# A change to a kernel

A Trainium2 kernel in raw Bass. Each change is traced through the code before it is run; then its result is given, and at the end why.

## The inputs

From the reference program:

~~~python
D_MODEL = 2048
BATCH = 1
SEQ = 256
DEPTH = 1
N_HEADS = 16
QK_NOPE_DIM = 128
QK_ROPE_DIM = 64
QK_HEAD_DIM = QK_NOPE_DIM + QK_ROPE_DIM
V_HEAD_DIM = 128
Q_LORA_RANK = 512
KV_LORA_RANK = 512
ROPE_THETA = 10000.0
Q_BLOCK = 128
POOL_WINDOWS = (2, 4, 8, 16)
POOL_GROUPS = 4
POOL_GROUP_DIM = D_MODEL // 8
POOL_WIDTH = POOL_GROUPS * POOL_GROUP_DIM
N_BRANCHES = 2
D_FF = (8 * D_MODEL + 3 * 256 - 1) // (3 * 256) * 256
EPS = 1e-6
IN_SPLITS = (Q_LORA_RANK, KV_LORA_RANK, QK_ROPE_DIM, POOL_WIDTH, N_BRANCHES * D_MODEL)
D_IN = sum(IN_SPLITS)
CHUNK = 64
SB_HEADS = 8
SB_HEAD_DIM = 128
SB_WIDTH = SB_HEADS * SB_HEAD_DIM
SGU_GROUPS = 8
SGU_GROUP_DIM = 128
SGU_WIDTH = SGU_GROUPS * SGU_GROUP_DIM
SGU_LEN = 128
D_FF_2 = 4 * D_MODEL
IN_COLS = 3 * SB_WIDTH + 2 * SGU_WIDTH + 2 * D_MODEL
_drawn_inputs = setup_inputs
def setup_inputs(seed=0):
    out = dict(first_inputs(seed))
    for name, value in second_inputs(seed + 1).items():
        if name != "x":
            out[name + "_2"] = value
    return out
def setup_inputs(seed=0):
    import zlib
    import numpy as np
    out = dict(_drawn_inputs(seed))
    spreads = {}
    factors = {'attn_norm_g': 4.413,
     'b_gate': 8.0,
     'q_a_norm_g': 8.0,
     'kv_a_norm_g': 8.0,
     'q_norm_g': 8.0,
     'k_norm_g': 8.0,
     'pool_scale': 14.532,
     'ffn_norm_g': 12.816,
     'g_q_2': 200.0,
     'g_k_2': 200.0,
     'sgu_ln_g_2': 38.384,
     'sgu_ln_b_2': 200.0,
     'b_spatial_2': 31.616,
     'g_mix_2': 5.24,
     'g_ff_2': 8.0}
    for name, (base, spread) in spreads.items():
        noise = np.random.default_rng([zlib.crc32(name.encode()), seed]).standard_normal(out[name].shape)
        drawn = base * np.exp(spread * noise) if base else spread * noise
        out[name] = __import__('jax').numpy.asarray(drawn.astype(out[name].dtype))
    for name, factor in factors.items():
        out[name] = (out[name] * factor).astype(out[name].dtype)
    return out
~~~

## The kernel

This version passes the check below. Parts that the changes do not touch are left out, as marked.

~~~python
import numpy as np
import concourse.bass as bass
from concourse import mybir
F32 = mybir.dt.float32
F32R = mybir.dt.float32r
I32 = mybir.dt.int32
ALU = mybir.AluOpType
ACT = mybir.ActivationFunctionType
AX = mybir.AxisListType
P = 128
TOK = 2
S = TOK * P
D = 2048
KC = D // P
N = 512
EPS = 1e-6
Q_RANK, KV_RANK, ROPE, POOL = 512, 512, 64, 1024
NOPE, VDIM, HEADS = 128, 128, 16
# ... lines 19 to 26 left out
PAIRS = HEADS // 2
SM_SCALE = QK ** -0.5
SB = 1024
SB_HEADS = 8
# ... lines 31 to 38 left out
RAW = 4
SPLIT = 4
LEAD = 4
LO_CREDIT = 2 * RAW
# ... lines 43 to 48 stand in the diff
TWO_PI = 2 * np.pi
PI_1 = 6.28125
# ... lines 51 to 77 left out
class At:
    def __init__(self, name, i=0):
        gran = panel = 0
# ... lines 81 to 91 left out
    def gran(self, p, k=0):
        return self.i * self.per + (self.gran0 + self.starts[p] + k)
    def slot(self, p, k=0):
        return (self.gran0 + self.starts[p] + k) % SPLIT
# ... lines 96 to 103 left out
    def pair(self, p):
        return (self.panel0 + p) % 2
def two_blocks(nc, x, positions, attn_norm_g, w_in, b_gate, q_a_norm_g, w_q_b, kv_a_norm_g, w_kv_b,
# ... lines 107 to 117 left out
    xres = place("xres", [P, TOK, D])
# ... lines 119 to 121 left out
    w_hi = place("w_hi", [P, SPLIT, 2, N], F32R)
    w_lo = place("w_lo", [P, SPLIT, 2, N], F32R)
    mix = place("mix", [P, TOK, 2 * D])
    act_t = place("act_t", [P, KC, S])
    low_at = at_byte[0]
    low_hi = place("low_hi", [P, 8, S], F32R)
    low_lo = place("low_lo", [P, 8, S], F32R)
    qk_t = place("qk_t", [P, 16, S], offset=low_at)
# ... lines 130 to 140 left out
    def part(start, *shape):
        size = int(np.prod(shape))
        ap = arena[:, start:start + size]
        if len(shape) == 2:
            return ap.rearrange("p (a b) -> p a b", a=shape[0])
        if len(shape) == 3:
            return ap.rearrange("p (a b c) -> p a b c", a=shape[0], b=shape[1])
        return ap
# ... lines 149 to 174 left out
    turn_out = part(5120, 4, 4 * TOK, 32)
# ... lines 176 to 178 left out
    turn_t = [turn_out, part(3072, 4, 4 * TOK, 32)]
# ... lines 180 to 182 left out
    vb = part(4096, TOK, SB)
    z_neg = part(0, 384)
# ... lines 185 to 191 stand in the diff
    qk_sq = mix[:, 1, D + 1024:2 * D].rearrange("p (a b) -> p a b", a=TOK)
    ln_g, ln_b = mix[:, 0, 0:SGU], mix[:, 0, SGU:2 * SGU]
    ws_raw = mix[:, 1, 0:1024].rearrange("p (g j) -> p g j", g=GROUPS)
    ws_t = mix[:, 1, 1024:2048].rearrange("p (g i) -> p g i", g=GROUPS)
# ... lines 196 to 198 left out
    cq_rows = mix[:, :, D:D + N]
    ckv_rows = mix[:, :, D + N:D + 2 * N]
    u_rows = mix[:, :, D + 2 * N:2 * D]
    ident = con[:, C_ID:C_ID + P]
    causal = con[:, C_CAUSAL:C_CAUSAL + 384]
    after = con[:, C_AFTER:C_AFTER + P]
# ... lines 205 to 214 left out
    ln_mv, ln_inv = small[:, 40:44], small[:, 44:46]
    ln_stats = small[:, 48:72]
# ... lines 217 to 222 stand in the diff
    lo_ready = sem("lo_ready")
    gran_used = sem("gran_used")
# ... lines 225 to 244 left out
    lhs_ready = sem("lhs_ready")
# ... lines 246 to 252 left out
    low_ready = sem("low_ready")
# ... lines 254 to 271 left out
    av_stored = sem("av_stored")
# ... lines 273 to 278 left out
    moved = sem("moved")
    hid_hi_ready = sem("hid_hi_ready")
    moved_taken = sem("moved_taken")
# ... lines 282 to 293 left out
    log_a = sem("log_a")
# ... lines 295 to 300 stand in the diff
        return ap.rearrange("(t p) n -> p t n", p=P)
    block = nc.Block()
    with block:
        @block.sync
        def _(sp):
            def load(at, p, w, col, row0=0, groups=None):
                kch, n = at.panels[p]
                for g in range(kch // 4) if groups is None else groups:
                    k = 2 * g
                    sp.wait_ge(lo_ready, at.gran(p, k) + 2)
# ... lines 311 to 316 left out
            for b in range(4):
                blk = slice(b * N, (b + 1) * N)
                if b == 0:
                    sp.dma_start(xres[:, 0, blk], x[0, 0:P, blk]).then_inc(x_first, 16)
                    sp.dma_start(xres[:, 1, blk], x[0, P:S, blk]).then_inc(x_loaded[0], 16)
                else:
                    sp.dma_start(xres[:, :, blk], token_rows(x[0])[:, :, blk]).then_inc(x_loaded[b], 16)
                if b < 2:
                    rows = w1[b * 4 * P:(b + 1) * 4 * P, COL_POOL:COL_POOL + N].rearrange("(c p) n -> p c n", p=P)
                    sp.dma_start(raw[:, b, 0:2, :], rows[:, 0:2]).then_inc(raw_first[b], 16)
                    sp.dma_start(raw[:, b, 2:4, :], rows[:, 2:4]).then_inc(raw_loaded[b], 16)
# ... lines 328 to 385 left out
            with sp.Fori(0, NB2 - 2) as i:
                ffn2_block(At("ffn2", i), i)
            ffn2_block(At("ffn2_last"), NB2 - 2)
# ... lines 389 to 399 stand in the diff
                pool.dma_start(dst, row.partition_broadcast(P)).then_inc(loaded[what], 16)
# ... lines 401 to 416 left out
            nc.gpsimd.memset(mix[:, :, D:2 * D], 1.0).then_inc(mix_ones, 1)
# ... lines 418 to 421 left out
            def move(b, first=False, src=turn_in, dst=turn_out):
                pool.wait_ge(flipped, b + 1)
                if not first:
                    pool.wait_ge(moved_taken, b)
                pool.sem_inc(moving, 1)
                for f in range(4):
                    for a in range(4):
                        pool.dma_start(dst[f * 32:(f + 1) * 32, a], src[a * 32:(a + 1) * 32, f]
                                       ).then_inc(moved, 16)
            def move_rows(n):
                pool.wait_ge(row_flipped, n + 1)
                if n >= 2:
                    r, f, kq = BLOCKS[n - 2]
                    pool.wait_ge(lhs_ready, 8 * f + 2 * kq + 2)
# ... lines 436 to 465 left out
        def _(act):
            def hi(at, p, k0, k1, after_panel=None):
                for k in range(k0, k1):
                    width = at.panels[p][1] if after_panel is None else after_panel
                    act.wait_ge(raw_loaded[at.raw_slot(p, k)], at.loads(p, k))
                    act.wait_ge(gran_used, at.gran(p, k) + 1)
                    h = (at.gran0 + at.starts[p] + k) % 2
                    nc.scalar.activation(w_hi[:, at.slot(p, k), :, 0:width],
                                         raw[:, at.raw_slot(p, k), 2 * h:2 * h + 2, 0:width],
                                         ACT.Copy).then_inc(hi_ready, 1)
            def panel_done(at, p):
                act.wait_ge(gran_used, at.end(p) + SPLIT)
# ... lines 478 to 489 left out
            def x_norm(n_roots):
                root(n_roots, x_inv, x_inv)
            def piece(r, p, free=None):
                act.wait_ge(turned, {1: 3, 2: 5, 3: 13, 4: 15, 5: 17}[r] + p)
                if free is not None:
                    act.wait_ge(gran_used, free)
                kq, t = p // 2, p % 2
                nc.scalar.activation(lhs_hi[:, 4 * kq:4 * kq + 4, t * P:(t + 1) * P],
                                     aux[:, p % 4, :].rearrange("p (c t) -> p c t", c=4),
                                     ACT.Copy).then_inc(lhs_hi_ready, 1)
# ... lines 500 to 505 left out
            def first_half(b):
                act.wait_ge(raw_first[b], 16)
                act.wait_ge(gran_used, at.gran(0, 2 * b) + 1)
                nc.scalar.activation(w_hi[:, at.slot(0, 2 * b), :, :], raw[:, b, 0:2, :],
                                     ACT.Copy).then_inc(hi_ready, 1)
            def scaled_pieces(kq):
                for p in (2 * kq, 2 * kq + 1):
                    t = p % 2
                    act.wait_ge(scaled, p + 1)
                    nc.scalar.activation(lhs_hi[:, 4 * kq:4 * kq + 4, t * P:(t + 1) * P],
                                         mix[:, t, kq * N:(kq + 1) * N].rearrange("p (c t) -> p c t", c=4),
                                         ACT.Copy).then_inc(lhs_hi_ready, 1)
            def moved_block(n, kq, free):
                act.wait_ge(row_moved[n % 2], 256 * (n // 2) + 256)
                act.wait_ge(gran_used, free)
                nc.scalar.activation(hid_rows(lhs_hi, 4 * kq), turn_t[n % 2].rearrange("p a n i -> p n a i"),
                                     ACT.Copy).then_inc(lhs_hi_ready, 2)
            def refill(kq):
                nc.scalar.activation(lhs_hi[:, 4 * kq:4 * kq + 4, :], act_t[:, 4 * kq:4 * kq + 4, :],
                                     ACT.Copy).then_inc(lhs_hi_ready, 1)
# ... lines 526 to 537 left out
            act.sem_inc(gran_used, SPLIT)
# ... lines 539 to 604 left out
            def turned_low():
                for q in range(4):
                    act.wait_ge(low_turned, q + 1)
                    c0, t = 4 * (q // 2), q % 2
                    nc.scalar.activation(low_hi[:, c0:c0 + 4, t * P:(t + 1) * P],
                                         aux[:, q, :].rearrange("p (c t) -> p c t", c=4),
                                         ACT.Copy).then_inc(low_hi_ready, 1)
# ... lines 612 to 631 left out
            def attend_d(u):
                act.wait_ge(p_turned, u)
                nc.scalar.activation(p_t, aux[:, 2:4, 0:384], ACT.Copy).then_inc(p_copied, 1)
            def attend_e(u):
                act.wait_ge(av_done, u)
                nc.scalar.activation(act_t[:, bass.ds(u * 2 - 2, 2), :],
                                     aux[:, 0, :].rearrange("p (h t) -> p h t", h=2), ACT.Copy
                                     ).then_inc(av_stored, 1)
# ... lines 640 to 650 left out
            def sub(at, p, u, has_last, last=False):
                if has_last:
# ... lines 653 to 655 left out
                if has_last:
# ... lines 657 to 660 left out
                if has_last:
                    attend_c(u)
# ... lines 663 to 668 stand in the diff
                if has_last:
                    attend_e(u)
# ... lines 671 to 681 stand in the diff
                for s in range(2):
                    sub(At("heads", i), 3 * s, i * 2 + (1 + s), True)
            sub(At("heads_last"), 0, PAIRS - 1, True, True)
            at = At("attn_o")
            attend_a(PAIRS)
            hi(at, 0, 4, 8)
            attend_b(PAIRS)
            hi(at, 0, 8, 10)
            attend_c(PAIRS)
            hi(at, 0, 10, 12)
            attend_d(PAIRS)
# ... lines 693 to 707 left out
            def hid_turn(b, c0=0, first=0):
                act.wait_ge(moved, (b + first) * 256 + 256)
                nc.scalar.activation(hid_rows(low_hi, c0), turn_out.rearrange("p a n i -> p n a i"),
                                     ACT.Copy).then_inc(hid_hi_ready, 1)
# ... lines 712 to 720 left out
            x_norm(11)
            act.wait_ge(x_inv_ready, 2)
            gate_function(at, 0, 0, ACT.Sigmoid, pairs[at.pair(0)][:])
            hi(at, 1, 4, 8)
# ... lines 725 to 732 stand in the diff
                    hi(at, 2 + j, 0, 2)
                hi(at, 5, 2, 4)
                if last:
# ... lines 736 to 755 left out
            def values2(at, p):
                panel_done(at, p)
                for t in range(TOK):
                    nc.scalar.activation(vb[:, t, (p - 8) * N:(p - 7) * N], pairs[at.pair(p)][:, t, :],
                                         ACT.Copy, scale=x_inv[:, t:t + 1])
                act.drain().then_inc(gelu_done, 1)
            def next_key(head):
# ... lines 763 to 768 stand in the diff
            for p in range(1, 10):
                panel_done(at, p - 1)
                src = pairs[at.pair(p - 1)]
                if p <= 4:
                    act.wait_ge(qk2_sq, 2 * p - 1)
                    for t in range(TOK):
                        nc.scalar.activation(qk_sq[:, t, :], src[:, t, :], ACT.Square,
                                             scale=x_inv[:, t:t + 1])
# ... lines 777 to 786 stand in the diff
                        nc.scalar.activation(dst[:, t, (p - 1) % 2 * N:((p - 1) % 2 + 1) * N], src[:, t, :],
                                             ACT.Gelu, scale=x_inv[:, t:t + 1])
                    act.drain().then_inc(gelu_done, 1)
                    if p == 6:
                        act.wait_ge(moved, 256 * (T_WS + 1))
                        nc.scalar.activation(ws_t.rearrange("p g (a i) -> p g a i", a=4),
                                             turn_out.rearrange("p a n i -> p n a i"),
# ... lines 794 to 800 stand in the diff
                    def gated_half(b):
                        act.wait_ge(moved, 256 * (T_US + b + 1))
# ... lines 803 to 812 stand in the diff
                act.wait_ge(z_done, head + 1)
# ... lines 814 to 818 left out
                nc.scalar.activation(v_head, vb[:, :, bass.ds(head * P, P)], ACT.Copy)
                act.drain().then_inc(values_copied, 1)
                hi(at, p, 4, 6)
                if not last:
                    next_key(head + 1)
# ... lines 824 to 826 left out
                if last:
                    for kq in range(3):
                        act.wait_ge(gran_used, at.gran(p, 2 * kq + 2) + SPLIT)
# ... lines 830 to 839 left out
                act.wait_ge(av_done, head + PAIRS + 1)
                nc.scalar.activation(act_t[:, bass.ds(head + 8, 1), :].rearrange("p a t -> p (a t)"),
                                     aux[:, 2, 0:S], ACT.Copy)
                act.drain().then_inc(av_stored, 1)
# ... lines 844 to 858 left out
                hi(at, p, 8, 12)
# ... lines 860 to 867 stand in the diff
                hi(at, 0, 4, 8)
# ... lines 869 to 874 left out
                if last:
# ... lines 876 to 883 left out
        def _(dve):
            v = nc.vector
            def lo(at, p, k0, k1, width=None):
                for k in range(k0, k1):
                    n = at.panels[p][1] if width is None else width
                    h = (at.gran0 + at.starts[p] + k) % 2
                    dve.wait_ge(hi_ready, at.gran(p, k) + 1)
                    v.tensor_tensor(w_lo[:, at.slot(p, k), :, 0:n],
                                    raw[:, at.raw_slot(p, k), 2 * h:2 * h + 2, 0:n],
                                    w_hi[:, at.slot(p, k), :, 0:n].bitcast(F32),
                                    ALU.subtract).then_inc(lo_ready, 1)
            def panel_done(at, p):
                dve.wait_ge(gran_used, at.end(p) + SPLIT)
            def inverse_root(n_roots, dst, src, count, between=None):
                v.tensor_scalar(dst, src, 1.0 / count, EPS, ALU.mult, ALU.add).then_inc(ms_ready, 1)
# ... lines 899 to 903 left out
            def x_norm(n_sums, n_roots):
                dve.wait_ge(sumsq, n_sums + 1)
                v.tensor_reduce(ss[:, 0:2], x_ss, AX.X, ALU.add)
                dve.drain()
                inverse_root(n_roots, x_inv, ss[:, 0:2], D)
                dve.sem_inc(x_inv_ready, 1)
# ... lines 910 to 914 left out
            def pieces(n_hi, kq):
                for p in (2 * kq, 2 * kq + 1):
                    dst = slice(p % 2 * P, (p % 2 + 1) * P)
                    dve.wait_ge(lhs_hi_ready, n_hi + p + 1)
                    v.tensor_tensor(lhs_lo[:, 4 * kq:4 * kq + 4, dst],
                                    aux[:, p % 4, :].rearrange("p (c t) -> p c t", c=4),
                                    lhs_hi[:, 4 * kq:4 * kq + 4, dst].bitcast(F32),
                                    ALU.subtract).then_inc(lhs_ready, 1)
            def refill(n_hi, kq):
                dve.wait_ge(lhs_hi_ready, n_hi + kq + 1)
                c = slice(4 * kq, 4 * kq + 4)
                v.tensor_tensor(lhs_lo[:, c, :], act_t[:, c, :], lhs_hi[:, c, :].bitcast(F32),
                                ALU.subtract).then_inc(lhs_ready, 2)
# ... lines 928 to 934 left out
            def moved_block(n_hi, n, kq):
                dve.wait_ge(lhs_hi_ready, n_hi + 2 * kq + 2)
                v.tensor_tensor(hid_rows(lhs_lo, 4 * kq), turn_t[n % 2].rearrange("p a n i -> p n a i"),
                                hid_rows(lhs_hi, 4 * kq).bitcast(F32), ALU.subtract).then_inc(lhs_ready, 2)
# ... lines 939 to 998 left out
            dve.sem_inc(lo_ready, LO_CREDIT)
# ... lines 1000 to 1004 left out
            for b in range(4):
# ... lines 1006 to 1011 left out
                for p in (2 * b, 2 * b + 1):
                    t = p % 2
                    dve.wait_ge(lhs_hi_ready, p + 1)
                    v.tensor_tensor(lhs_lo[:, 4 * b:4 * b + 4, t * P:(t + 1) * P],
                                    mix[:, t, b * N:(b + 1) * N].rearrange("p (c t) -> p c t", c=4),
                                    lhs_hi[:, 4 * b:4 * b + 4, t * P:(t + 1) * P].bitcast(F32),
                                    ALU.subtract).then_inc(lhs_ready, 1)
# ... lines 1019 to 1027 left out
            def low_norm(p, n_sums, n_roots, gains, rows):
# ... lines 1029 to 1032 left out
                for t in range(TOK):
                    ins = v.scalar_tensor_tensor(rows[:, t, :], pairs[at.pair(p)][:, t, :],
                                                 cq_inv[:, t:t + 1], gains, ALU.mult, ALU.mult)
                dve.drain().then_inc(evac_done, 1)
            for p in range(1, 5):
                if p > 1:
                    lo(at, p, 0, 4)
                panel_done(at, p - 1)
                if p <= 2:
# ... lines 1042 to 1047 stand in the diff
                if p == 4:
                    dve.wait_ge(loaded["qk"], 32)
                    dve.wait_ge(kr_sq, 1)
                    for t in range(TOK):
                        v.scalar_tensor_tensor(krr[:, t, :], pairs[at.pair(2)][:, 1, t * ROPE:(t + 1) * ROPE],
                                               x_inv[:, t:t + 1], gain_k[:, NOPE:QK], ALU.mult, ALU.mult)
                    dve.drain().then_inc(evac_done, 1)
                    rope(krr[:], krr[:], part(256, TOK, ROPE), part(384, TOK, ROPE), None)
# ... lines 1056 to 1062 stand in the diff
            lo(nxt, 0, 0, 4)
            for j in range(8):
                dve.wait_ge(low_hi_ready, j // 2 * 2 + 2)
                v.scalar_tensor_tensor(low_lo[:, j, :], aux[:, j // 2, (j % 2) * S:(j % 2 + 1) * S],
                                       cols[:, j:j + 1], low_hi[:, j, :].bitcast(F32),
                                       ALU.mult, ALU.subtract).then_inc(low_ready, 1)
            panel_done(at, 4)
# ... lines 1070 to 1078 left out
            def turned_low():
                for q in range(4):
                    dve.wait_ge(low_hi_ready, 8 + q + 1)
                    c0, t = 4 * (q // 2), q % 2
                    v.tensor_tensor(low_lo[:, c0:c0 + 4, t * P:(t + 1) * P],
                                    aux[:, q, :].rearrange("p (c t) -> p c t", c=4),
                                    low_hi[:, c0:c0 + 4, t * P:(t + 1) * P].bitcast(F32),
                                    ALU.subtract).then_inc(low_ready, 1)
# ... lines 1087 to 1121 left out
            def sub(at, p, u, has_last, last=False):
# ... lines 1123 to 1129 left out
                if has_last:
                    attend_c(u)
                lo(at, p + 2, 0, 2)
                panel_done(at, p)
                dve.wait_ge(loaded["bias"], u * 16 + 16)
                for t in range(TOK):
                    v.scalar_tensor_tensor(gate_tmp[:, t, :], pairs[at.pair(p)][:, t, :], x_inv[:, t:t + 1],
                                           bias, ALU.mult, ALU.add)
# ... lines 1138 to 1143 stand in the diff
                qp = pairs[at.pair(p + 1)][:, :, 0:2 * QK].rearrange("p t (h d) -> p t h d", h=2)
                v.tensor_tensor(q_rows, qp, gain_q.unsqueeze(1).unsqueeze(1).broadcast_to([P, TOK, 2, QK]),
                                ALU.mult)
# ... lines 1147 to 1154 stand in the diff
                dve.wait_ge(kv_sq, u + 1)
                v.tensor_reduce(ss[:, 4:8].rearrange("p (t h) -> p t h", t=TOK), squares[:, :, :, 0:NOPE],
                                AX.X, ALU.add)
                kp = pairs[at.pair(p + 2)][:].rearrange("p t (h d) -> p t h d", h=2)[:, :, :, 0:NOPE]
                v.tensor_tensor(k_rows[:, :, :, 0:NOPE], kp,
                                gain_k[:, 0:NOPE].unsqueeze(1).unsqueeze(1).broadcast_to([P, TOK, 2, NOPE]),
                                ALU.mult)
# ... lines 1162 to 1168 stand in the diff
            with dve.Fori(0, (PAIRS - 2) // 2) as i:
                for s in range(2):
                    sub(At("heads", i), 3 * s, i * 2 + (1 + s), True)
            sub(At("heads_last"), 0, PAIRS - 1, True, True)
            def add_branch(pair, col):
                a = mix[:, :, bass.ds(col + D, N)]
                m = mix[:, :, bass.ds(col, N)]
                v.tensor_tensor(a, a, pairs[pair][:], ALU.mult)
                dve.drain().then_inc(evac_done, 1)
                v.tensor_tensor(m, m, a, ALU.add)
                dve.drain().then_inc(rows_ready, 2)
            def add_x(at, p, col, pair=None):
                panel_done(at, p)
                xs = xres[:, :, col:col + N]
                ps = pairs[at.pair(p) if pair is None else pair][:]
# ... lines 1184 to 1192 left out
            dve.wait_ge(av_stored, PAIRS)
# ... lines 1194 to 1229 left out
            def hid_turn(b, c0=0):
                dve.wait_ge(hid_hi_ready, b + 1)
                v.tensor_tensor(hid_rows(low_lo, c0), turn_out.rearrange("p a n i -> p n a i"),
                                hid_rows(low_hi, c0).bitcast(F32), ALU.subtract).then_inc(moved_taken, 1)
            def flip(b, src, dst=turn_in):
                if b is not None:
                    dve.wait_ge(moved, b * 256)
# ... lines 1237 to 1257 left out
            x_norm(3, 11)
            silu_gate(at, 0, 0)
            lo(at, 1, 4, 8)
            lo(at, 1, 8, 12)
# ... lines 1262 to 1269 stand in the diff
                lo(at, 3, 0, 2)
                times_up(at, 1, i + 1)
                for j in range(4):
                    lo(at, 2 + j, 4, 6)
                    if last and j == 2:
# ... lines 1275 to 1368 left out
            def head2(at, p, head, last=False):
# ... lines 1370 to 1395 left out
                dve.wait_ge(gate_out, head + PAIRS + 1)
# ... lines 1397 to 1403 left out
            dve.wait_ge(av_stored, 2 * PAIRS)
# ... lines 1405 to 1426 left out
            def last_mix():
                panel_done(at, 1)
                add_branch(at.pair(1), 3 * N)
# ... lines 1430 to 1432 left out
            def relu_square(at, b, src):
# ... lines 1434 to 1436 left out
                                           ALU.mult, ALU.mult)
# ... lines 1438 to 1445 stand in the diff
                lo(at, 1, 0, 2)
# ... lines 1447 to 1449 left out
                for j in range(4):
                    lo(at, 1 + j, 4, 6)
                    if last and j == 2:
                        hid_turn(NB1 + NB2 - 1, 4)
                    add_x(at, 1 + j, j * N, j % 2)
            with dve.Fori(0, NB2 - 2) as i:
# ... lines 1456 to 1485 stand in the diff
                ps = pairs[at.pair(p)] if ps is None else ps
                kch = at.panels[p][0]
                groups = range(kch // 4) if groups is None else groups
# ... lines 1489 to 1495 stand in the diff
            def pieces(r, f, kq):
                pe.wait_ge(rows_ready, 8 * r + 2 * kq + 2)
                for p in (2 * kq, 2 * kq + 1):
                    if p >= 4:
                        pe.wait_ge(lhs_ready, 8 * f + p - 3)
                    for c in range(4):
                        ins = turn(aux[:, p % 4, c * P:(c + 1) * P],
                                   mix[:, p % 2, (4 * kq + c) * P:(4 * kq + c + 1) * P])
                    ins.then_inc(turned, 1)
            def gemm_after(at, f, left, c0=0, r=None, ps=None):
                for g in range(4):
                    pe.wait_ge(lhs_ready, 8 * f + 2 * g + 2)
# ... lines 1508 to 1533 left out
            def first_granule(k):
                s = at.slot(0, k)
                ps = pairs[at.pair(0)]
                parts = [(c, t, 2 * k + c, slice(t * P, (t + 1) * P)) for t in range(TOK) for c in range(2)]
                pe.wait_ge(hi_ready, at.gran(0, k) + 1)
# ... lines 1539 to 1542 left out
                for c, t, ch, tok in parts:
                    if c == 0:
                        pe.wait_ge(lhs_ready, k // 2 * 2 + t + 1)
                    nc.tensor.matmul(ps[:, t, :], lhs_lo[:, ch, tok], w_hi[:, s, c, :], start=False, stop=False)
                pe.wait_ge(lo_ready, at.gran(0, k) + 1 + LO_CREDIT)
                for c, t, ch, tok in parts:
                    mm = nc.tensor.matmul(ps[:, t, :], lhs_hi[:, ch, tok], w_lo[:, s, c, :], start=False,
                                          stop=ch == KC - 1)
                mm.then_inc(gran_used, 1)
# ... lines 1552 to 1561 left out
            for k in range(KC // 2):
                pe.wait_ge(lo_ready, at.gran(2, k) + 1 + LO_CREDIT)
                s = at.slot(2, k)
                for c in range(2):
                    ch = 2 * k + c
                    nc.tensor.matmul(dst, w_hi[:, s, c, 0:P], lhs_hi[:, ch, :], start=ch == 0, stop=False)
                    nc.tensor.matmul(dst, w_lo[:, s, c, 0:P], lhs_hi[:, ch, :], start=False, stop=False)
                    mm = nc.tensor.matmul(dst, w_hi[:, s, c, 0:P], lhs_lo[:, ch, :], start=False,
                                          stop=ch == KC - 1)
                mm.then_inc(gran_used, 1)
# ... lines 1572 to 1580 left out
            for c in range(8):
                dst = aux[:, c // 2, (c % 2) * S:(c % 2 + 1) * S]
                ch = slice(c * P, (c + 1) * P)
                nc.tensor.matmul(dst, u_rows[:, 0, ch], pool_a[:, c // 2, 0:S], start=True, stop=False)
                mm = nc.tensor.matmul(dst[:, P:S], u_rows[:, 1, ch], pool_a[:, c // 2, S:S + P],
                                      start=False, stop=True)
                if c % 2:
                    mm.then_inc(pool_mm, 1)
            gemm(at, 4, wide)
            pe.wait_ge(pool_out, 1)
            for j in range(8):
                dst = aux[:, j // 2, (j % 2) * S:(j % 2 + 1) * S]
                g, d = j // 2, j % 2
                for c in range(2):
                    mm = nc.tensor.matmul(dst, w_grp[:, g, c, d * P:(d + 1) * P], act_t[:, 2 * g + c, :],
                                          start=c == 0, stop=c == 1)
                if j % 2:
                    mm.then_inc(pool_mm, 1)
            with pe.Fori(0, 2) as i:
                for p in range(2):
                    for g in range(2):
                        pe.wait_ge(low_ready, 4 * g + 4)
# ... lines 1603 to 1621 left out
            def score(u):
                pe.wait_ge(qk_copied, u)
                parts = [(h, t, slice(t * P, (2 * t + 1) * P)) for h in range(2) for t in range(TOK)]
# ... lines 1625 to 1627 left out
                for h, t, c in parts:
                    mm = nc.tensor.matmul(aux[:, h, c], q_rope[:, t * P:(t + 1) * P],
                                          k_rope[:, h, 0:(t + 1) * P], start=False, stop=t == 1)
                mm.then_inc(scored, 1)
# ... lines 1632 to 1637 left out
            def values(u):
                pe.wait_ge(p_copied, u)
                for h in range(2):
                    dst = aux[:, 0, h * S:(h + 1) * S]
                    nc.tensor.matmul(dst, v_rows[:, 0, h, :], p_t[:, h, 0:S], start=True, stop=False)
                    mm = nc.tensor.matmul(dst[:, P:S], v_rows[:, 1, h, :], p_t[:, h, S:S + P],
                                          start=False, stop=True)
                mm.then_inc(av_done, 1)
            def sub(at, p, u, has_last):
                gemm(at, p, wide, groups=[0, 1])
                if has_last:
                    turn_qk(u)
                else:
                    turn_low()
                gemm(at, p, wide, groups=[2])
# ... lines 1653 to 1663 stand in the diff
            sub(At("heads_first"), 0, 0, False)
            with pe.Fori(0, (PAIRS - 2) // 2) as i:
                for s in range(2):
                    sub(At("heads", i), 3 * s, i * 2 + (1 + s), True)
            sub(At("heads_last"), 0, PAIRS - 1, True)
            at = At("attn_o")
            pe.wait_ge(lhs_ready, 10)
# ... lines 1671 to 1685 stand in the diff
            gemm(at, 4, wide)
            gemm(at, 5, wide)
            at = At("out")
            gemm_after(at, 2, wide, 0, 1)
            for p in range(1, 4):
                gemm(at, p, wide)
            at = At("ffn_first")
            gemm_after(at, 3, wide, 0, 2)
            gemm(at, 1, wide)
            def block(at, i, last=False):
                gemm(at, 0, wide)
                gemm(at, 1, wide)
                pe.wait_ge(moved_taken, i + 1)
# ... lines 1699 to 1704 left out
            pe.wait_ge(moved_taken, NB1)
# ... lines 1706 to 1711 left out
            def spatial():
                pe.wait_ge(ln_done, 1)
                for g in range(GROUPS):
                    mm = nc.tensor.matmul(aux[:, g // 2, (g % 2) * S:(g % 2 + 1) * S].rearrange("p (t d) -> p t d", t=TOK),
                                          ws_t[:, g, :], vs[:, :, g * P:(g + 1) * P], start=True, stop=True)
                    if g % 2:
                        mm.then_inc(sgu_mm, 1)
# ... lines 1719 to 1747 left out
            for g in range(2):
                pe.wait_ge(lhs_ready, 8 * 5 + 2 * g + 2)
                gemm(at, 0, wide, 0, [g])
            for g in range(2):
                pe.wait_ge(lhs_ready, 8 * 5 + 2 * g + 6)
# ... lines 1753 to 1761 left out
            for p in range(1, 4):
                gemm(at, p, wide)
            at = At("ffn2_first")
            gemm_after(at, 7, wide, 0, 5)
            def block2(at, i, last=False):
                gemm(at, 0, wide, ps=third)
                pe.wait_ge(moved_taken, i + (NB1 + T_FF2 + 1))
                for j in range(4):
                    gemm(at, 1 + j, low, ps=pairs[j % 2])
            with pe.Fori(0, NB2 - 2) as i:
                block2(At("ffn2", i), i)
# ... lines 1773 to 1780 stand in the diff
        "sgu_ln_g_2", "sgu_ln_b_2", "w_spatial_2", "b_spatial_2", "w_oa_2", "w_ob_2", "w_out_2",
        "g_ff_2", "w_ff1_2", "w_ff2_2"]
# ... lines 1783 to 1797 left out
        lo = np.maximum(dst + 1 - w, 0)
# ... lines 1799 to 1816 left out
~~~

## The check

Each version is built for the chip and then run in the instruction-level simulator with its race detector on. The run must end, and the outputs must be finite and agree with the reference within bounds. A version can fail by a data race, a semaphore race, a deadlock, NaN or inf, wrong values, a read of memory that it has not written, or a refusal by the build. The simulator fills memory that was never written with NaN and refuses most reads of bytes that still belong to an earlier tile.

## Change 1, to the kernel above

~~~diff
--- before.py
+++ after.py
@@ -43,6 +43,7 @@
 EVAC_CREDIT = 2
 NB1 = D_FF // N
 NB2 = D_FF2 // N
+TAIL = [(0, 3 * N, 4 * N), (1, 3 * N, 3 * N + 256), (1, 3 * N + 256, 4 * N)]
 T_QK, T_WS, T_US, T_FF2 = NB1, NB1 + 4, NB1 + 5, 7
 C_ID, C_CAUSAL, C_AFTER, C_ONES, C_PAST, C_FREQ = 0, 128, 512, 640, 768, 896
 C_END = 928
@@ -185,7 +186,7 @@
     z_pos = part(384, 384)
     z_abs = part(768, 384)
     att = part(1152, 384)
-    k_head = part(1536, S)
+    k_head = mix[:, 1, (SB_HEADS - 1) * N:(SB_HEADS - 1) * N + S]
     v_head = part(1792, TOK, P)
     gain_qk = mix[:, 0, D:2 * D]
     qk_rows = mix[:, 1, D:D + 1024].rearrange("p (a b) -> p a b", a=TOK)
@@ -217,6 +218,7 @@
     pairs = [nc.alloc_psum_tensor(f"pair{i}", [P, TOK, N], F32) for i in range(2)]
     aux = nc.alloc_psum_tensor("aux", [P, 4, N], F32)
     third = aux[:, 2:4, :]
+    tail_bank = [pairs[1][:, 0, :], pairs[1][:, 1, :], aux[:, 0, :]]
     sem = nc.alloc_semaphore
     raw_loaded = [sem(f"raw_loaded{r}") for r in range(RAW)]
     hi_ready = sem("hi_ready")
@@ -295,6 +297,8 @@
     a_exp = sem("a_exp")
     a_ready = sem("a_ready")
     out_done = sem("out_done")
+    tail_mm = sem("tail_mm")
+    tail_rows = sem("tail_rows")
     def hid_rows(low, c0):
         return low[:, c0:c0 + 4, :].rearrange("p c (t a i) -> p (c t) a i", t=TOK, a=4)
     def token_rows(ap):
@@ -389,11 +393,14 @@
             for j in range(4):
                 load(At("ffn2_last"), 5 + j, w_ff2_2[0], j * N, (NB2 - 1) * N)
             last = At("ffn2_last")
-            for j in range(4):
+            for j in range(3):
                 sp.wait_ge(evac_done, last.panel(5 + j) + 1 + EVAC_CREDIT)
                 sp.dma_start(token_rows(out[0])[:, :, j * N:(j + 1) * N],
                              xres[:, :, j * N:(j + 1) * N]).then_inc(out_done, 16)
-            sp.wait_ge(out_done, 4 * 16)
+            for n, (t, c0, c1) in enumerate(TAIL):
+                sp.wait_ge(tail_rows, n + 1)
+                sp.dma_start(out[0, t * P:(t + 1) * P, c0:c1], xres[:, t, c0:c1]).then_inc(out_done, 16)
+            sp.wait_ge(out_done, (3 + len(TAIL)) * 16)
         @block.gpsimd
         def _(pool):
             def to_all(dst, row, what):
@@ -663,6 +670,9 @@
                 hi(at, p + 2, 0, 2)
                 if has_last:
                     attend_d(u)
+                if last:
+                    panel_done(at, p)
+                    refill(0)
                 act.wait_ge(gate_in, u + 1)
                 nc.scalar.activation(gate_tmp, gate_tmp, ACT.Sigmoid).then_inc(gate_out, 1)
                 rows_q(at, p + 1, u)
@@ -671,11 +681,10 @@
                 hi(at, p + 2, 2, 4, N)
                 if last:
                     act.drain()
-                    refill(0)
+                    refill(1)
                 rows_kv(at, p + 2, u)
                 hi(at, p + 2, 4, 6, N)
                 if last:
-                    refill(1)
                     refill(2)
             sub(At("heads_first"), 0, 0, False)
             with act.Fori(0, (PAIRS - 2) // 2) as i:
@@ -725,8 +734,9 @@
             hi(at, 1, 8, 12)
             def block(at, i, last=False):
                 hi(at, 0, 4, 8)
+                hi(at, 1, 0, 2)
                 hid_turn(i)
-                hi(at, 1, 0, 4)
+                hi(at, 1, 2, 4)
                 gate_function(at, 0, i + 1, ACT.Sigmoid, pairs[at.pair(0)][:])
                 hi(at, 1, 4, 8)
                 for j in range(4):
@@ -763,6 +773,10 @@
                 nc.scalar.activation(k_head, qk_t[:, bass.ds(head + 8, 1), :].rearrange("p a t -> p (a t)"),
                                      ACT.Copy)
                 act.drain().then_inc(keys_copied, 1)
+            def qk_moved(b):
+                act.wait_ge(moved, 256 * (T_QK + b + 1))
+                nc.scalar.activation(hid_rows(qk_t, 4 * b), turn_out.rearrange("p a n i -> p n a i"),
+                                     ACT.Copy).then_inc(moved_taken, 1)
             x_norm(12)
             hi(at, 0, 8, 12)
             act.wait_ge(x_inv_ready, 3)
@@ -777,10 +791,10 @@
                     act.drain().then_inc(qk2_sq, 1)
                     hi(at, p, 4, 5)
                     root(12 + p, inv, inv)
-                    hi(at, p, 5, 12)
-                    act.wait_ge(moved, 256 * (T_QK + p))
-                    nc.scalar.activation(hid_rows(qk_t, 4 * p - 4), turn_out.rearrange("p a n i -> p n a i"),
-                                         ACT.Copy).then_inc(moved_taken, 1)
+                    hi(at, p, 5, 7)
+                    if p > 1:
+                        qk_moved(p - 2)
+                    hi(at, p, 7, 12)
                 elif p <= 8:
                     dst = vs if p <= 6 else us
                     for t in range(TOK):
@@ -794,7 +808,10 @@
                                              ACT.Copy).then_inc(moved_taken, 1)
                         act.drain().then_inc(ws_ready, 1)
                         root(17, ln_inv, ln_inv)
-                    hi(at, p, 4, 12)
+                    hi(at, p, 4, 7)
+                    if p == 5:
+                        qk_moved(3)
+                    hi(at, p, 7, 12)
                 else:
                     values2(at, 8)
                     hi(at, 9, 4, 6)
@@ -803,10 +820,10 @@
                         nc.scalar.activation(hid_rows(act_t, 4 * b), us_t.rearrange("p a n i -> p n a i"),
                                              ACT.Copy).then_inc(moved_taken, 1)
                     gated_half(0)
-                    hi(at, 9, 6, 10)
+                    hi(at, 9, 6, 8)
+                    next_key(0)
+                    hi(at, 9, 8, 10)
                     gated_half(1)
-                    act.drain()
-                    next_key(0)
                     hi(at, 9, 10, 12)
             values2(at, 9)
             def head2(at, p, head, last=False):
@@ -860,8 +877,8 @@
             bridge(5, at, 3, nxt, lambda: squares_of(2, at, 2))
             squares_of(3, at, 3)
             at = At("ffn2_first")
+            x_norm(18)
             hi(at, 0, 8, 12)
-            x_norm(18)
             act.wait_ge(x_inv_ready, 4)
             gate_function(at, 0, NB1, ACT.Relu, pairs[at.pair(0)][:])
             def block2(at, i, last=False):
@@ -1042,6 +1059,8 @@
                     for t in range(TOK):
                         v.tensor_scalar(u_rows[:, t, (p - 1) * N:p * N], pairs[at.pair(p - 1)][:, t, :],
                                         x_inv[:, t:t + 1], None, ALU.mult)
+                        if p == 2:
+                            lo(at, 2, 4 + 2 * t, 6 + 2 * t)
                     dve.drain().then_inc(evac_done, 1)
                 if p == 2:
                     rope_tables()
@@ -1056,7 +1075,8 @@
                 if p == 4:
                     dve.wait_ge(loaded["cq"], 32)
                     low_norm(3, 1, 1, gain_cq, cq_rows)
-                lo(at, p, 4, 8)
+                if p != 2:
+                    lo(at, p, 4, 8)
                 if p == 1:
                     rope_angles()
             nxt = At("pool")
@@ -1138,6 +1158,9 @@
                 dve.drain().then_inc(evac_done, 1)
                 dve.sem_inc(gate_in, 1)
                 dve.sem_inc(bias_used, 1)
+                if last:
+                    dve.wait_ge(av_stored, PAIRS - 2)
+                    refill(8, 0)
                 dve.wait_ge(q_sq, u * 2 + 1)
                 v.tensor_reduce(ss[:, 0:4].rearrange("p (t h) -> p t h", t=TOK), squares, AX.X, ALU.add)
                 dve.drain().then_inc(q_sq, 1)
@@ -1147,8 +1170,7 @@
                 dve.drain().then_inc(evac_done, 1)
                 lo(at, p + 2, 2, 4, N)
                 if last:
-                    dve.wait_ge(av_stored, PAIRS - 2)
-                    refill(8, 0)
+                    refill(8, 1)
                 dve.wait_ge(gate_out, u + 1)
                 m = mix[:, :, bass.ds(u * N, N)]
                 v.tensor_tensor(m, m, gate_tmp, ALU.mult)
@@ -1162,7 +1184,6 @@
                 dve.drain().then_inc(evac_done, 1)
                 lo(at, p + 2, 4, 6, N)
                 if last:
-                    refill(8, 1)
                     refill(8, 2)
             sub(At("heads_first"), 0, 0, False)
             dve.wait_ge(mix_ones, 1)
@@ -1262,8 +1283,9 @@
             times_up(at, 1, None)
             def block(at, i, last=False):
                 lo(at, 0, 4, 8)
+                lo(at, 1, 0, 2)
                 hid_turn(i)
-                lo(at, 1, 0, 4)
+                lo(at, 1, 2, 4)
                 silu_gate(at, 0, i + 1)
                 lo(at, 1, 4, 8)
                 lo(at, 2, 0, 2)
@@ -1438,8 +1460,8 @@
                 dve.drain().then_inc(evac_done, 1)
                 dve.sem_inc(hid_ready, 1)
                 flip(b + T_FF2, by_chunk(hid))
+            x_norm(5, 18)
             lo(at, 0, 8, 12)
-            x_norm(5, 18)
             relu_square(at, NB1, pairs[at.pair(0)][:])
             def block2(at, i, last=False):
                 lo(at, 0, 4, 8)
@@ -1456,30 +1478,32 @@
                 block2(At("ffn2", i), i)
             at = At("ffn2_last")
             block2(at, NB2 - 2, True)
-            for j in range(4):
+            for j in range(3):
                 if j < 2:
                     lo(at, 5 + j, 4, 6)
                 add_x(at, 5 + j, j * N, j % 2)
+            for n, (t, c0, c1) in enumerate(TAIL):
+                dve.wait_ge(tail_mm, n + 1)
+                v.tensor_tensor(xres[:, t, c0:c1], xres[:, t, c0:c1], tail_bank[n][:, 0:c1 - c0], ALU.add)
+                dve.drain().then_inc(tail_rows, 1)
         @block.tensor
         def _(pe):
-            def group(at, p, g, left, c0, ps, start, stop):
+            def granule(at, p, k, left, c0, ps, start=True, stop=True):
                 kch, n = at.panels[p]
                 hi_t, lo_t = left
-                for h in range(2):
-                    k = 2 * g + h
-                    pe.wait_ge(lo_ready, at.gran(p, k) + 1 + LO_CREDIT)
-                    s = at.slot(p, k)
-                    for c in range(2):
-                        ch = 2 * k + c
-                        for t in range(TOK):
-                            tok = slice(t * P, (t + 1) * P)
-                            x_hi, x_lo = hi_t[:, c0 + ch, tok], lo_t[:, c0 + ch, tok]
-                            nc.tensor.matmul(ps[:, t, 0:n], x_hi, w_hi[:, s, c, 0:n],
-                                             start=start and ch == 0, stop=False)
-                            nc.tensor.matmul(ps[:, t, 0:n], x_hi, w_lo[:, s, c, 0:n], start=False, stop=False)
-                            mm = nc.tensor.matmul(ps[:, t, 0:n], x_lo, w_hi[:, s, c, 0:n], start=False,
-                                                  stop=stop and ch == kch - 1)
-                    mm.then_inc(gran_used, 1)
+                s = at.slot(p, k)
+                parts = [(c, t, c0 + 2 * k + c, slice(t * P, (t + 1) * P)) for c in range(2) for t in range(TOK)]
+                pe.wait_ge(hi_ready, at.gran(p, k) + 1)
+                for c, t, ch, tok in parts:
+                    nc.tensor.matmul(ps[:, t, 0:n], hi_t[:, ch, tok], w_hi[:, s, c, 0:n],
+                                     start=start and k == 0 and c == 0, stop=False)
+                for c, t, ch, tok in parts:
+                    nc.tensor.matmul(ps[:, t, 0:n], lo_t[:, ch, tok], w_hi[:, s, c, 0:n], start=False, stop=False)
+                pe.wait_ge(lo_ready, at.gran(p, k) + 1 + LO_CREDIT)
+                for c, t, ch, tok in parts:
+                    mm = nc.tensor.matmul(ps[:, t, 0:n], hi_t[:, ch, tok], w_lo[:, s, c, 0:n], start=False,
+                                          stop=stop and 2 * k + c == kch - 1)
+                mm.then_inc(gran_used, 1)
             def bank_free(at, p):
                 pe.wait_ge(evac_done, at.panel(p) - 1 + EVAC_CREDIT)
             def gemm(at, p, left, c0=0, groups=None, ps=None, start=True, stop=True):
@@ -1489,7 +1513,8 @@
                 if groups[0] == 0:
                     bank_free(at, p)
                 for g in groups:
-                    group(at, p, g, left, c0, ps, start, stop)
+                    granule(at, p, 2 * g, left, c0, ps, start, stop)
+                    granule(at, p, 2 * g + 1, left, c0, ps, start, stop)
             wide, low = (lhs_hi, lhs_lo), (low_hi, low_lo)
             def turn(dst, src):
                 return nc.tensor.transpose(dst, src, ident[0:src.shape[0], :])
@@ -1653,11 +1678,13 @@
                 if has_last:
                     score(u)
                 gemm(at, p, wide, groups=[3])
+                if not has_last:
+                    pe.wait_ge(low_ready, 12)
+                bank_free(at, p + 1)
+                granule(at, p + 1, 0, low, 0, pairs[at.pair(p + 1)])
                 if has_last:
                     turn_p(u)
-                else:
-                    pe.wait_ge(low_ready, 12)
-                gemm(at, p + 1, low)
+                granule(at, p + 1, 1, low, 0, pairs[at.pair(p + 1)])
                 if has_last:
                     values(u)
                 gemm(at, p + 2, low, 4)
@@ -1671,15 +1698,20 @@
             gemm(at, 0, wide, groups=[0], stop=False)
             pe.wait_ge(lhs_ready, 12)
             gemm(at, 0, wide, groups=[1], stop=False)
+            pe.wait_ge(lhs_ready, 14)
+            granule(at, 0, 4, wide, 0, pairs[at.pair(0)], stop=False)
             turn_qk(PAIRS)
-            pe.wait_ge(lhs_ready, 14)
-            gemm(at, 0, wide, groups=[2], stop=False)
+            granule(at, 0, 5, wide, 0, pairs[at.pair(0)], stop=False)
+            bank_free(at, 1)
+            granule(at, 1, 0, wide, 0, pairs[at.pair(1)], stop=False)
             score(PAIRS)
-            gemm(at, 1, wide, groups=[0], stop=False)
+            granule(at, 1, 1, wide, 0, pairs[at.pair(1)], stop=False)
+            granule(at, 1, 2, wide, 0, pairs[at.pair(1)], stop=False)
             turn_p(PAIRS)
-            gemm(at, 1, wide, groups=[1], stop=False)
+            granule(at, 1, 3, wide, 0, pairs[at.pair(1)], stop=False)
             values(PAIRS)
-            gemm(at, 1, wide, groups=[2], stop=False)
+            granule(at, 1, 4, wide, 0, pairs[at.pair(1)], stop=False)
+            granule(at, 1, 5, wide, 0, pairs[at.pair(1)], stop=False)
             pe.wait_ge(lhs_ready, 16)
             for p in range(2):
                 gemm(at, 2 + p, wide, KC - 4, start=False)
@@ -1773,8 +1805,19 @@
             at = At("ffn2_last")
             block2(at, NB2 - 2, True)
             pe.wait_ge(moved_taken, NB1 + NB2 + T_FF2)
-            for j in range(4):
+            for j in range(3):
                 gemm(at, 5 + j, low, 4, ps=pairs[j % 2])
+            bank_free(at, 8)
+            pe.wait_ge(lo_ready, at.gran(8, 1) + 1 + LO_CREDIT)
+            for n, (t, c0, c1) in enumerate(TAIL):
+                tok, cs = slice(t * P, (t + 1) * P), slice(c0 - 3 * N, c1 - 3 * N)
+                for ch in range(4):
+                    s, c = at.slot(8, ch // 2), ch % 2
+                    ps = tail_bank[n][:, 0:c1 - c0]
+                    nc.tensor.matmul(ps, low_hi[:, 4 + ch, tok], w_hi[:, s, c, cs], start=ch == 0, stop=False)
+                    nc.tensor.matmul(ps, low_hi[:, 4 + ch, tok], w_lo[:, s, c, cs], start=False, stop=False)
+                    mm = nc.tensor.matmul(ps, low_lo[:, 4 + ch, tok], w_hi[:, s, c, cs], start=False, stop=ch == 3)
+                mm.then_inc(tail_mm, 1)
 _INS = ["x", "positions", "attn_norm_g", "w_in", "b_gate", "q_a_norm_g", "w_q_b", "kv_a_norm_g",
         "w_kv_b", "q_norm_g", "k_norm_g", "w_attn_o", "w_pool_grp", "pool_scale", "w_pool_o", "w_out",
         "ffn_norm_g", "w_ffn_gate", "w_ffn_up", "w_ffn_down", "g_mix_2", "w_in_2", "g_q_2", "g_k_2",
~~~

### Trace

1. The diff, in order.
 - Constants: `TAIL` (three pieces of columns 1536..2048), `tail_bank`, and semaphores `tail_mm`, `tail_rows`.
 - `k_head`: from arena floats 1536..1792 to `mix[:, 1, 3584:3840]`.
 - SP: three full output stores, then three tail stores, then a wait for 96.
 - ACT: `refill(0)` and `refill(1)` earlier in the last `sub`; `hi(at, 1, 0, 2)` before `hid_turn`; `qk_moved` a panel later; `next_key(0)` before `gated_half(1)` with a drain removed; `x_norm(18)` before `hi`.
 - DVE: matching moves, `lo(at, 2, 4 + 2 * t, 6 + 2 * t)` between two evacuations, and the tail adds.
 - PE: `group` becomes `granule`, with orders changed in `sub`, "attn_o" and the tail.

2. `granule`: is a start flag lost? `parts` runs (c0,t0),(c0,t1),(c1,t0),(c1,t1). The start matmul is the first write of each t at k=0. `pairs` is [P,2,512] fp32, so each t is one 2 KiB bank and the two starts clear different banks. The last product with `w_lo` at `2 * k + c == kch - 1` stops both t. The hi·hi and lo·hi products read only `w_hi`, covered by `pe.wait_ge(hi_ready, at.gran(p, k) + 1)`; `w_lo` is read after the `lo_ready` wait. `gran_used` rises once per granule, on the last matmul, and matmuls complete in order. Correct.

3. `sub` on PE: granule 0 of panel p+1 now precedes `turn_p(u)`. It needs its conversions and `bank_free(at, p + 1)`, that is, panel p-1 evacuated, which the previous sub's DVE did. With p of 8 granules, p+1 is indices 8, 9, whose slots need indices 4, 5 used, both inside p. ACT reaches `hi(at, p + 2, 0, 2)` (indices 10, 11; needing 6, 7) before `attend_d(u)`, the stage that waits for `p_turned`. No printed wait for `turn_p` stands ahead of these conversions. For the first sub, `low_ready` 12 is still awaited before the first `low` operand is read.

4. "attn_o": panel 0 has six granules here (groups 0..2), so ACT's `hi(at, 0, 4, 8)` makes panel 0 granules 4, 5 and panel 1 granules 0, 1. Old order: `turn_qk`, 4, 5, `score`. New order: 4, `turn_qk`, 5, panel 1 granule 0, `score`, 1, 2, `turn_p`.
 Suspicion: ACT runs `attend_a(PAIRS)` before `hi(at, 0, 4, 8)`; if `attend_a` waited for `turn_qk(PAIRS)`, PE and ACT would block each other. Its body is left out. The stages are a, hi 4–8, b, hi 8–10, c, hi 10–12, d. d waits for `p_turned` and e for `av_done`, so a may be a step before the turn, with b copying and c following the score, or a itself may copy. The printed lines do not establish the cycle, and it stays the main reservation.
 `lhs_ready` 14 comes from the third refill in the last sub. Neither engine passes a printed wait on `turn_qk(PAIRS)` before it. Panel 1 granule 0 is index 6, in the same `hi` call ahead of `attend_b`; granule 2 is index 8, ahead of `attend_c`. `bank_free(at, 1)` needs the KV panel of the last sub evacuated, which DVE does there.

5. Early `refill(0)`: does it overwrite `lhs_hi` still in use? `panel_done(at, p)` on ACT waits for the end of the last wide panel of the section, and p+1, p+2 read `low`. DVE has passed its own `panel_done(at, p)` before `refill(8, 0)`. The source `act_t[0:4]` was stored by `attend_e(1)` and `attend_e(2)`, six and five subs earlier; DVE waits for `av_stored` 6. ACT's own read is no longer behind the printed `act.drain()`. PE's reuse of aux for later pairs plausibly orders it, but those lines are left out; no fault is shown. `lhs_hi_ready` still takes 9, 10, 11 in that order, and DVE asks 9, 10, 11. `refill(1)` and `refill(2)` remain after the drain.

6. Gated blocks of the first feed-forward: `hi(at, 1, 0, 2)` is indices 8, 9 and needs panel 0 granules 0..5 consumed, depending on nothing in `hid_turn`. PE runs panels 0 and 1 before `moved_taken`. DVE's order matches ACT's. Closed.

7. DVE p == 2: `lo` covers 4..6 then 6..8, the same four granules, and the `if p != 2` skips the duplicate. They now precede the evacuation of panel 1. They need PE to consume panel 2 granules 0..3; panel 2 uses the other pair, freed by panel 0's evacuation at p = 1. No printed cycle.

8. `qk_moved`: b = 0, 1, 2 run at p = 2, 3, 4 and b = 3 at p = 5, waiting 256·(T_QK+b+1). The old wait at p was 256·(T_QK+p) with b = p-1, the same numbers. Order on `moved_taken` is unchanged: T_QK..T_QK+3, then `T_WS` at p = 6. Pool's move b needs `moved_taken` b, so move T_QK+3 waits for `qk_moved(2)` at p = 4, before `qk_moved(3)` at p = 5. No cycle, and `qk_t` is complete, with drains in p = 6, before `next_key(0)`.

9. `k_head`: bytes shared with `qk_sq` (`mix[:, 1, 3072:4096]`), last used by p = 4, with `next_key(0)` at p = 9. `qk_rows` ends at 3072, `ws_t` at 2048, and `gain_qk` is in row 0. The removed drain sat between `gated_half(1)` and the arena write; the new place is outside the arena, and `keys_copied` still follows a drain. Column 3584 is the eighth 512-column slice, where head 7's gate would land; the head's `z_done` precedes ACT's value copy. The homes of `vs` and `us` are in left-out lines, so no overlap is shown.

10. `x_norm` before conversion at "ffn2_first": both engines swap alike. ACT's squares precede it, and the root exchange needs no granule of 8..12. No block.

11. Tail. `bank_free(at, 8)` requires panel 6 evacuated, the last reader of `pairs[1]`; panel 7 is in `pairs[0]`. aux bank 0 was last used by head 7's scores, whose readers fed `keep_ready`, which PE awaited. Three pieces sit in three distinct banks, so DVE reading piece n and PE writing piece n+1 never share a bank; the PSUM collision rule of the Trainium skill is met. Weights: `lo(at, 6, 4, 6)` makes panel 8's two granules, and PE waits for the second. Widths are 512, 256, 256; `cs` is 0:512, 0:256, 256:512. Panel 8 no longer raises `gran_used` or `evac_done`; the removed `add_x` and SP store were its printed waiters. `tail_mm` and `tail_rows` reach 1, 2, 3 with ordered increments; each add is drained before its store. `out_done` is 6·16 = 96. Correct.

12. Weighing: the printed chains close. The riskiest new order is granule 4 ahead of `turn_qk(PAIRS)`, a hang only if the hidden `attend_a` waits for that turn. The riskiest new bytes are `k_head` in `mix`; the old users end at `if p <= 4`. No fault follows from the printed lines, so the forecast is that the version passes, a deadlock being the main alternative.

Verdict before the run: it passes the check (chance of passing: 66 in 100).

### Result

The version passed the check. It also gave the right result on a Trainium2 chip.

## Why change 1 passed

A near version failed with a data race:

~~~text
PsumBankConflict: PSUM bank conflict (core 0): DVE READ(pair1) and the earlier PE WRITE(pair1) both use PSUM bank 3, partitions 0-31, and nothing orders them: the earlier instruction is PE instruction #11750 and engine DVE is only synchronized with PE instructions through #11738.
Prior Instruction I-13002 :  PE Matmult out=[dt.float32@pair1_set+768:[[1024, 128], [1, 256]]] in=[dt.float32r@w_hi_53_set+3840:[[4096, 128], [1, 256]], dt.float32r@low_lo_58_set+1920:[[2048, 128], [1, 128]]] start_tensor_calc=False stop_tensor_calc=True tile_size=(128, 128) tile_position=(0, 0)  update:S[tail_mm]++1
[cut]
~~~

From that version to this one:

~~~diff
--- before.py
+++ after.py
@@ -219,4 +219,5 @@
     aux = nc.alloc_psum_tensor("aux", [P, 4, N], F32)
     third = aux[:, 2:4, :]
+    tail_bank = [pairs[1][:, 0, :], pairs[1][:, 1, :], aux[:, 0, :]]
     sem = nc.alloc_semaphore
     raw_loaded = [sem(f"raw_loaded{r}") for r in range(RAW)]
@@ -1484,5 +1485,5 @@
             for n, (t, c0, c1) in enumerate(TAIL):
                 dve.wait_ge(tail_mm, n + 1)
-                v.tensor_tensor(xres[:, t, c0:c1], xres[:, t, c0:c1], pairs[1][:, t, c0 - 3 * N:c1 - 3 * N], ALU.add)
+                v.tensor_tensor(xres[:, t, c0:c1], xres[:, t, c0:c1], tail_bank[n][:, 0:c1 - c0], ALU.add)
                 dve.drain().then_inc(tail_rows, 1)
         @block.tensor
@@ -1809,11 +1810,10 @@
             bank_free(at, 8)
             pe.wait_ge(lo_ready, at.gran(8, 1) + 1 + LO_CREDIT)
-            for t, c0, c1 in TAIL:
+            for n, (t, c0, c1) in enumerate(TAIL):
                 tok, cs = slice(t * P, (t + 1) * P), slice(c0 - 3 * N, c1 - 3 * N)
                 for ch in range(4):
                     s, c = at.slot(8, ch // 2), ch % 2
-                    ps = pairs[1][:, t, cs]
-                    first = ch == 0
-                    nc.tensor.matmul(ps, low_hi[:, 4 + ch, tok], w_hi[:, s, c, cs], start=first, stop=False)
+                    ps = tail_bank[n][:, 0:c1 - c0]
+                    nc.tensor.matmul(ps, low_hi[:, 4 + ch, tok], w_hi[:, s, c, cs], start=ch == 0, stop=False)
                     nc.tensor.matmul(ps, low_hi[:, 4 + ch, tok], w_lo[:, s, c, cs], start=False, stop=False)
                     mm = nc.tensor.matmul(ps, low_lo[:, 4 + ch, tok], w_hi[:, s, c, cs], start=False, stop=ch == 3)
~~~

The change could most easily have broken in the new tail. There DVE adds piece n while PE already multiplies piece n+1, since PE does not wait for DVE between pieces. What keeps this right is `tail_bank = [pairs[1][:, 0, :], pairs[1][:, 1, :], aux[:, 0, :]]`: the three pieces sit in three different banks.

The near version used `pairs[1][:, t, cs]`. Both pieces with t = 1 then fell in one 2 KiB bank, at columns 0:256 and 256:512. The message names `pair1_set+768`, which is 512 + 256 and so the last piece, in bank 3. DVE is synchronized through #11738 and the write is #11750. The gap of 12 is exactly one piece's matmuls, 4 chunks of 3. The DVE read is therefore likely the add of the middle piece after `dve.wait_ge(tail_mm, n + 1)` with n = 1.

That wait does order piece 1's data, but nothing orders its read against the writes of piece 2. The deciding rule is in the Trainium skill's PSUM page and in the message: two engines collide by bank and 32-partition quadrant, even at disjoint columns. The page says the chip raises an error for this. The near version on a chip: not run.

The trace in hindsight. The forecast was right. Step 11 decided it: "Three pieces sit in three distinct banks", with the collision rule applied to DVE's read beside PE's next write.

Step 7 is false at "They now precede the evacuation of panel 1": the calls sit inside the loop over t, so granules 4 and 5 follow the evacuation of t = 0, granules 6 and 7 follow both, and only the drain with `evac_done` comes later.

Step 4's doubt about `attend_a` rested on left-out lines; the passing run shows no such hang. Step 5 on reuse of aux, step 9 on the homes of `vs` and `us` and on head 7's gate, and step 11 on the last users of aux bank 0 rested partly on unprinted lines; no fault appeared there.

To carry over. When an output is split into pieces so that VectorE drains one while TensorE computes the next, check that neighbouring pieces lie in different PSUM banks (or quadrants). Disjoint columns and a semaphore on the finished piece do not order the read against the next piece's writes.
